# A change to a kernel

A Trainium2 kernel in raw Bass for eight cores. Each change is traced through the code before it is run; then its result is given, and at the end why.

## The inputs

From the reference program:

~~~python
D_MODEL = 1024
BATCH = 1
SEQ = 1024
DEPTH = 1
CHUNK = 64
LEFT_CHUNKS = 8
BAND_CHUNKS = LEFT_CHUNKS + 1
BAND = BAND_CHUNKS * CHUNK
MAX_REL = 128
N_REL = (CHUNK - 1) + MAX_REL + 1
CONV_WIDTH = D_MODEL // 2
CONV_KERNEL = 31
ATT_HEADS = 8
ATT_HEAD_DIM = 64
ATT_WIDTH = ATT_HEADS * ATT_HEAD_DIM
MEM_LEN = 256
MEM_HEADS = 4
MEM_HEAD_DIM = 128
MEM_WIDTH = MEM_HEADS * MEM_HEAD_DIM
N_BRANCHES = 3
D_FF = 2816
EPS = 1e-6
MASK_VALUE = -1e30
COL_CONV = 2 * CONV_WIDTH
COL_ATT = 3 * ATT_WIDTH
COL_MEM = MEM_WIDTH
COL_GATE = N_BRANCHES * D_MODEL
IN_COLS = COL_CONV + COL_ATT + COL_MEM + COL_GATE
kernel_name = "chunk_causal_hybrid_conformer_block"
_drawn_inputs = setup_inputs
def setup_inputs(seed: int = 0) -> dict:
    key = jax.random.key(seed)
    ks = jax.random.split(key, 24)
    L = DEPTH
    def nrm(k, shape, scale):
        return jax.random.normal(k, shape, jnp.float32) * scale
    def gain(k, shape):
        return 1.0 + nrm(k, shape, 0.05)
    return {
        "x": nrm(ks[0], (BATCH, SEQ, D_MODEL), 1.0),
        "mem": nrm(ks[1], (BATCH, MEM_LEN, D_MODEL), 1.0),
        "ffn1_norm": gain(ks[2], (L, D_MODEL)),
        "ffn1_w_up": nrm(ks[3], (L, D_MODEL, 2 * D_FF), D_MODEL ** -0.5),
        "ffn1_w_down": nrm(ks[4], (L, D_FF, D_MODEL), D_FF ** -0.5),
        "mix_norm": gain(ks[5], (L, D_MODEL)),
        "mem_norm": gain(ks[6], (L, D_MODEL)),
        "w_in": nrm(ks[7], (L, D_MODEL, IN_COLS), D_MODEL ** -0.5),
        "b_gate": nrm(ks[8], (L, N_BRANCHES * D_MODEL), 0.1),
        "conv_dw_w": nrm(ks[9], (L, CONV_KERNEL, CONV_WIDTH), CONV_KERNEL ** -0.5),
        "conv_dw_b": nrm(ks[10], (L, CONV_WIDTH), 0.02),
        "conv_ln_g": gain(ks[11], (L, CONV_WIDTH)),
        "conv_ln_b": nrm(ks[12], (L, CONV_WIDTH), 0.02),
        "conv_w_pw": nrm(ks[13], (L, CONV_WIDTH, D_MODEL), CONV_WIDTH ** -0.5),
        "att_rel_bias": nrm(ks[14], (L, ATT_HEADS, N_REL), 0.5),
        "att_w_o": nrm(ks[15], (L, ATT_WIDTH, D_MODEL), ATT_WIDTH ** -0.5),
        "mem_w_kv": nrm(ks[16], (L, D_MODEL, 2 * MEM_WIDTH), D_MODEL ** -0.5),
        "mem_w_o": nrm(ks[17], (L, MEM_WIDTH, D_MODEL), MEM_WIDTH ** -0.5),
        "w_out": nrm(ks[18], (L, D_MODEL, D_MODEL), D_MODEL ** -0.5),
        "ffn2_norm": gain(ks[19], (L, D_MODEL)),
        "ffn2_w_up": nrm(ks[20], (L, D_MODEL, 2 * D_FF), D_MODEL ** -0.5),
        "ffn2_w_down": nrm(ks[21], (L, D_FF, D_MODEL), D_FF ** -0.5),
        "final_norm": gain(ks[22], (D_MODEL,)),
    }
def setup_inputs(seed=0):
    import zlib
    import numpy as np
    out = dict(_drawn_inputs(seed))
    spreads = {}
    factors = {'mix_norm': 2.825,
     'mem_norm': 8.0,
     'b_gate': 4.669,
     'conv_dw_b': 15.666,
     'conv_ln_g': 10.698,
     'conv_ln_b': 29.339,
     'ffn2_norm': 3.012}
    for name, (base, spread) in spreads.items():
        noise = np.random.default_rng([zlib.crc32(name.encode()), seed]).standard_normal(out[name].shape)
        drawn = base * np.exp(spread * noise) if base else spread * noise
        out[name] = __import__('jax').numpy.asarray(drawn.astype(out[name].dtype))
    for name, factor in factors.items():
        out[name] = (out[name] * factor).astype(out[name].dtype)
    return out
~~~

## The kernel

This version passes the check below. Parts that the changes do not touch are left out, as marked.

~~~python
from contextlib import ExitStack
import concourse.bass as bass
from concourse import mybir
F32 = mybir.dt.float32
F32R = mybir.dt.float32r
ALU = mybir.AluOpType
ACT = mybir.ActivationFunctionType
AX = mybir.AxisListType
CORES = 8
P = 128
SEQ = 1024
OWN = SEQ // CORES
CHUNK = 64
BACK = 8 * CHUNK
LOC = BACK + OWN
HN = LOC // 2
LT = LOC // P
D = 1024
KT = D // P
D_FF = 2816
GROUPS = D_FF // (2 * P)
CONV = 512
CT = CONV // P
# ... lines 24 to 36 left out
BANK = 512
# ... lines 38 to 40 left out
TAP_AT = HALO - (TAPS - 1)
UNIT = 1024
# ... lines 43 to 52 left out
U_OUT = U_MIX + 12
U_FFN2 = U_OUT + 8
UNITS = U_FFN2 + 6 * GROUPS
# ... lines 56 to 61 stand in the diff
PIECE = UNIT // 2
SUMS = 4
WEIGHT_SUMS = (((1, 0), "add", (1, 1)), ((1, 1),), ((0, 0), "add", (0, 1)), ((0, 0),),
               ((0, 0), "add", (1, 1)), ((1, 0), "subtract", (0, 0)), ((0, 1), "subtract", (1, 1)))
ROW_SUMS = (((0, 0),), ((1, 0), "subtract", (0, 0)), ((1, 1),), ((0, 1), "subtract", (1, 1)),
            ((0, 0), "add", (1, 1)), ((0, 1), "add", (0, 0)), ((1, 0), "add", (1, 1)))
# ... lines 68 to 78 left out
for _g in range(1, GROUPS):
    STEPS += [("up", _g, j) for j in range(UPS)] + [("down", _g - 1, d) for d in range(KT)]
STEPS += [("down", GROUPS - 1, d) for d in range(KT)]
ALL_PIECES = [(kind, g, 2 * (i // 4) + h if kind == "down" else i) for kind, g, i in STEPS
              if kind == "up" or i % 4 == 0 for h in range(2 if kind == "down" else 1)]
WARM_UP = 12
# ... lines 85 to 92 stand in the diff
N_PAR = C_LNB + CT
MEM_AT = tuple(range(2, 2 + KT))
MEM_ITEMS = MH // 2
# ... lines 96 to 100 left out
MIX_BANK = (1, 2, 0, 3, 4, 5)
# ... lines 102 to 107 left out
def down_unit(base, g, c):
    return base + (6 * g + 8 + c if g < GROUPS - 1 else 6 * g + 4 + c)
# ... lines 110 to 142 left out
def program(nc, a, y_out):
    bias_rows = nc.dram_tensor("bias_rows", (HEADS, P, LOC), F32, kind="Internal").ap()
    with ExitStack() as ctx:
        def sem(name):
            return ctx.enter_context(nc.semaphore(name))
        at = [(nc.sbuf_base + 31) // 32 * 32]
        def size(shape):
            n = 4
            for s in shape[1:]:
                n *= s
            return (n + 31) // 32 * 32
        def place(name, shape, dt, offset):
            return nc.alloc_sbuf_tensor_at(name, shape, dt, offset=offset)
        def fixed(name, shape, dt=F32):
            o = at[0]
            at[0] += size(shape)
            assert at[0] <= nc.sbuf_usable_end
            return place(name, shape, dt, o)
        def region(n):
            o = at[0]
            at[0] += n
            assert at[0] <= nc.sbuf_usable_end
            here = [o]
            def inside(name, shape, dt=F32):
                t = place(name, shape, dt, here[0])
                here[0] += size(shape)
                assert here[0] <= o + n, name
                return t
            def again():
                here[0] = o
                return inside
            return again
        params = fixed("params", [P, N_PAR])
        ones = fixed("ones", [P, P])
        ident = fixed("ident", [P, P])
        eps = fixed("eps", [P, 1])
# ... lines 179 to 185 stand in the diff
        into = raw_region()
        into("f_raw", [P, F_RAW, UNIT])
        mem_tok = into("mem_tok", [P, MT, D])
        hi_region, lo_region = region(size([P, CUT, UNIT])), region(size([P, CUT, UNIT]))
        w_hi = hi_region()("w_hi", [P, CUT, UNIT], F32R)
        w_lo = lo_region()("w_lo", [P, CUT, UNIT], F32R)
        into = hi_region()
        f_hi, sums_a = into("f_hi", [P, F_CUT, PIECE], F32R), into("sums_a", [P, SUMS // 2, PIECE])
        into = lo_region()
# ... lines 195 to 200 left out
        into = h_region()
        s_hi = into("s_hi", [P, STRASSEN, KT // 2, HN], F32R)
        s_lo = into("s_lo", [P, STRASSEN, KT // 2, HN], F32R)
        into = h_region()
        h_hi, h_lo = into("h_hi", [P, KT, LOC], F32R), into("h_lo", [P, KT, LOC], F32R)
        gates = into("gates", [P, 3 * D])
        x_tok = into("x_tok", [P, D])
        g_ffn2, g_fin = into("g_ffn2", [P, D]), into("g_fin", [P, D])
# ... lines 209 to 217 stand in the diff
        qt, mqt = into("qt", [P, PAIRS, P]), into("mqt", [P, MH, P])
        glu_sig = into("glu_sig", [P, 2, CROWS])
        conv = into("conv", [P, CT, P])
        conv_tok = into("conv_tok", [P, CONV])
        om_hi, om_lo = into("om_hi", [P, MH, P], F32R), into("om_lo", [P, MH, P], F32R)
        into = x_region()
        into("before_conv", [P, 4 * BANK + CT * CROWS])
        bias_2 = into("bias_2", [P, LOC])
        into = x_region()
# ... lines 227 to 241 left out
        gained = place("gained", [P, KT, LOC], F32, both_hid_at)
        vals = hid_regions[0]()("vals", [P, LT, BANK])
        keys = hid_regions[1]()("keys", [P, PAIRS, LOC])
        into = hid_regions[1]()
        yt = into("yt", [P, KT // 2, P])
        yt_hi, yt_lo = into("yt_hi", [P, KT // 2, P], F32R), into("yt_lo", [P, KT // 2, P], F32R)
        into = hid_regions[0]()
        y, y_part, h2 = into("y", [P, D]), into("y_part", [P, BANK]), into("h2", [P, D])
        junk = hid_regions[0]()("junk", [P, D])
        act_region = region(4 * size([P, LOC]))
        into = act_region()
        up_gate, up_value = into("up_gate", [P, 2, LOC]), into("up_value", [P, 2, LOC])
        into = act_region()
        sq_sum, std, rstd = into("sq_sum", [P, LOC]), into("std", [P, LOC]), into("rstd", [P, LOC])
        into = act_region()
        squared = [into(f"squared{i}", [P, 2, LOC]) for i in range(2)]
        diagonal = act_region()("diagonal", [P, LOC])
        into = act_region()
        bias, probs = into("bias", [P, 2, LOC]), into("probs", [P, 2, LOC])
        into = act_region()
# ... lines 262 to 264 left out
        into = memt_region()
# ... lines 266 to 268 left out
        into = memt_region()
        pt = [into(f"pt{i}", [P, 2, LOC]) for i in range(2)]
        o_hi, o_lo = into("o_hi", [P, PAIRS, P], F32R), into("o_lo", [P, PAIRS, P], F32R)
        into = memt_region()
        hid2 = into("hid2", [P, 2, 2 * P])
        hid2t_hi = into("hid2t_hi", [P, 2, 2, P], F32R)
        hid2t_lo = into("hid2t_lo", [P, 2, 2, P], F32R)
        out = into("out", [P, D])
        ps = ctx.enter_context(nc.psum_tensor("ps", [P, 8 * BANK], F32))
        ps_banks = ps[:].rearrange("p (b c) -> p b c", b=8)
        def bank(b):
            return ps[:, b * BANK:(b + 1) * BANK]
        def halves(b):
            return ps_banks[:, b:b + 2, 0:HN]
        def split(t):
            return t.rearrange("p (i c) -> p i c", i=2)
# ... lines 285 to 293 stand in the diff
        gate_scaled, value_scaled = sem("gate_scaled"), sem("value_scaled")
        row_sum_done, s_hi_done, s_lo_done = sem("row_sum_done"), sem("s_hi_done"), sem("s_lo_done")
        mem_loaded, gates_loaded, mask_loaded, gains_loaded = (
            sem("mem_loaded"), sem("gates_loaded"), sem("mask_loaded"), sem("gains_loaded"))
        bias_loaded = [sem(f"bias_loaded{i}") for i in range(BIASES)]
        rows_stored, y_stored = sem("rows_stored"), sem("y_stored")
        sq_done, sum_done, total_done, std_done = sem("sq_done"), sem("sum_done"), sem("total_done"), sem("std_done")
        row_rcp_done, spread_done, rstd_spread = sem("row_rcp_done"), sem("spread_done"), sem("rstd_spread")
        rstd_done, scaled_done, h_hi_done, h_lo_done = (
            sem("rstd_done"), sem("scaled_done"), sem("h_hi_done"), sem("h_lo_done"))
        first_done, add_done = sem("first_done"), sem("add_done")
        silu_done, prod_done, hid_hi_done, hid_lo_done = (
            sem("silu_done"), sem("prod_done"), sem("hid_hi_done"), sem("hid_lo_done"))
        hid_lo_first = sem("hid_lo_first")
        down_done, acc_done = sem("down_done"), sem("acc_done")
        mem_sq_done, mem_std_done, mem_rstd_done, mem_scaled = (
            sem("mem_sq_done"), sem("mem_std_done"), sem("mem_rstd_done"), sem("mem_scaled"))
        mem_hi_done, mem_lo_done = sem("mem_hi_done"), sem("mem_lo_done")
        mk_out, mv_out, k_out, v_out = sem("mk_out"), sem("mv_out"), sem("k_out"), sem("v_out")
        x_turned, x_tok_done = sem("x_turned"), sem("x_tok_done")
        glu_sig_done, conv_in_done, tap_done, conv_turned = (
            sem("glu_sig_done"), sem("conv_in_done"), sem("tap_done"), sem("conv_turned"))
        ln_sum_done, ln_mean_done, ln_sq_done, ln_std_done = (
            sem("ln_sum_done"), sem("ln_mean_done"), sem("ln_sq_done"), sem("ln_std_done"))
        ln_rstd_done, ln_done, ln_turned, ct_done = (
            sem("ln_rstd_done"), sem("ln_done"), sem("ln_turned"), sem("ct_done"))
        ct_hi_done, ct_lo_done = sem("ct_hi_done"), sem("ct_lo_done")
        q_out, q_turned, qt_out = sem("q_out"), sem("q_turned"), sem("qt_out")
        bias_masked, qk_done, max_done, exp_done = sem("bias_masked"), sem("qk_done"), sem("max_done"), sem("exp_done")
        rcp_done, norm_done, p_turned, pt_out = sem("rcp_done"), sem("norm_done"), sem("p_turned"), sem("pt_out")
        pv_done, o_hi_done, o_lo_done = sem("pv_done"), sem("o_hi_done"), sem("o_lo_done")
        logits_done, sig_done, y_part_done, y_done = (
            sem("logits_done"), sem("sig_done"), sem("y_part_done"), sem("y_done"))
        y_turned, yt_done, yt_hi_done, yt_lo_done = (
            sem("y_turned"), sem("yt_done"), sem("yt_hi_done"), sem("yt_lo_done"))
        res_done, res_sq_done, res_sum_done, res_std_done, res_rstd_done = (
            sem("res_done"), sem("res_sq_done"), sem("res_sum_done"), sem("res_std_done"), sem("res_rstd_done"))
        h2_done, h2_turned, h2t_hi_done, h2t_lo_done = (
            sem("h2_done"), sem("h2_turned"), sem("h2t_hi_done"), sem("h2t_lo_done"))
# ... lines 333 to 340 stand in the diff
            i = raw_slot(u)[0]
            return in_two(w_raw[:, i, :]) if i < RAW else w_wide[:, 2 * (i - RAW):2 * (i - RAW) + 2, 0:PIECE]
        def lo_wait(engine, u):
# ... lines 344 to 391 left out
            ops.tensor_tensor(hid_lo[g % 2][:, t, :], hidden(g, t), hid_hi[g % 2][:, t, :].bitcast(F32),
                              ALU.subtract).then_inc(done, 1)
        block = ctx.enter_context(nc.Block())
# ... lines 395 to 401 stand in the diff
                elif kind == "up":
                    part, tile = i % 2, 1 - i // 2
                    sp.wait_ge(f_sum_done, sum_index(g, UPS - 2 + part) + 1)
                    sp.wait_ge(f_lo_done, piece_up(g, 2 * (3 if tile else 2) + part) + 1)
                else:
                    sp.wait_ge(f_lo_done, piece_down(g, i, 1) + 1)
            f_units = {}
# ... lines 409 to 419 stand in the diff
                if f >= F_RAW:
                    unit_used(*f_units[f - F_RAW])
                sp.dma_start(w_raw[:, f % F_RAW, :], a["weights"][f]).then_inc(w_loaded[f % F_RAW], 16)
            for u in range(UNITS):
                if U_WIDE <= u < U_MIX + 2 * RAW:
                    sp.wait_ge(w_used, U_GATE + (u - U_WIDE) * 3 // 4)
                slot, before = raw_slot(u)
                if before is not None and is_cut(before):
                    lo_wait(sp, before)
                elif before is not None:
                    sp.wait_ge(w_used, before + 1)
                elif slot < F_RAW:
                    unit_used(*f_units[F_UNITS - F_RAW + slot])
                elif slot < RAW:
# ... lines 434 to 440 stand in the diff
            nc.gpsimd.memset(eps[:], EPS).then_inc(const_ready, 1)
            nc.gpsimd.memset(ones[:], 1.0).then_inc(const_ready, 1)
            nc.gpsimd.memset(ident[:], 0.0).then_inc(const_ready, 1)
# ... lines 444 to 446 left out
            hidden_at = {piece_up(g + 1, 1): g for g in range(1, GROUPS - 1)}
# ... lines 448 to 457 left out
        def _(pe):
            def step(dst, stationary, moving, start, stop):
                (sh, sl), (mh, ml) = stationary, moving
                nc.tensor.matmul(dst, sh, mh, start=start, stop=False)
                nc.tensor.matmul(dst, sh, ml, start=False, stop=False)
                return nc.tensor.matmul(dst, sl, mh, start=False, stop=stop)
            def both(hi, lo, *at):
                return hi[at], lo[at]
            ALL = slice(None)
            def weight(u, at_col, width):
                s = (ALL, u % CUT, slice(at_col, at_col + width))
                return both(w_hi, w_lo, *s)
# ... lines 470 to 479 left out
            def spread_factors():
                pe.wait_ge(spread_done, 1)
                for r in range(LT):
                    to = 6 * BANK + r * P
# ... lines 484 to 491 left out
            def up_direct(n):
# ... lines 493 to 497 left out
                for k in range(KT):
                    if (n, k) == (4, 2):
                        row_totals()
                    elif (n, k) == (5, 2):
                        spread_factors()
                    mm = nc.tensor.matmul(bank(n)[:, 0:HN], w_raw[:, s, k * P:(k + 1) * P],
                                          gained[:, k, half * HN:(half + 1) * HN], start=k == 0, stop=k == KT - 1)
# ... lines 505 to 512 stand in the diff
                        mm = nc.tensor.matmul(bank(2 * s + half)[:, 0:HN], w_raw[:, s, k * P:(k + 1) * P],
                                              gained[:, k, half * HN:(half + 1) * HN], start=k == 0, stop=k == KT - 1)
                    return mm
                for k in range(KT):
                    pe.wait_ge(gained_done[k // (KT // 2)], k % (KT // 2) + 1)
                    mm = meet(0, k)
                    if k == KT - 1:
                        mm.then_inc(direct_done, 2)
# ... lines 521 to 524 left out
                mm.then_inc(direct_done, 2)
            def up(g, j):
# ... lines 527 to 529 left out
                elif j < 4 and g == 1:
                    pe.wait_ge(direct_out, j + 1)
# ... lines 532 to 723 left out
            def turn_probs(n):
# ... lines 725 to 729 left out
                for i in range(2 * MT if n < MEM_ITEMS else LT):
                    to = 5 * BANK + i * P
                    mm = nc.tensor.transpose(ps[:, to:to + P], probs[:, n % 2, i * P:(i + 1) * P], ident[:])
                mm.then_inc(p_turned, 1)
            def values(n):
                m, _ = probs_of(n)
                at_col = m % 2 * 2 * P
# ... lines 737 to 807 left out
            for n, (c, j) in enumerate(OUT_ORDER):
# ... lines 809 to 827 left out
                mm.then_inc(w_used, 1)
            def up2(g, js):
                for j in js:
# ... lines 831 to 840 left out
                    mm.then_inc(w_used, 1)
# ... lines 842 to 849 left out
            def down2(g):
                pe.wait_ge(hid2t_lo_done, g + 1)
                for c in range(2):
                    if g == GROUPS - 2 and c == 1:
# ... lines 854 to 859 stand in the diff
                    mm.then_inc(w_used, 1)
            up2(0, range(2))
            turn_res(1)
            up2(1, range(2))
            up2(0, range(2, 4))
            for g in range(GROUPS):
                if 0 < g < GROUPS - 1:
                    up2(g + 1, range(2))
                elif g == 0:
# ... lines 869 to 874 left out
        def _(act):
            cut_to = [0]
            def split_hi(n):
                for u in filter(is_cut, range(cut_to[0], min(n, UNITS))):
                    act.wait_ge(w_loaded[raw_slot(u)[0]], 16 * raw_count(u))
                    if u >= CUT:
                        act.wait_ge(w_used, cut_before(u) + 1)
# ... lines 882 to 885 left out
            def after(u):
                split_hi(u + CUT)
                act.wait_ge(w_used, u + 1)
            def copy(dst, src, done, scale=1.0):
                nc.scalar.activation(dst, src, ACT.Copy, scale=scale).then_inc(done, 1)
            def first_squares(i):
                for k in (2 * i, 2 * i + 1):
                    act.wait_ge(x_loaded[k], 16)
                if i >= 2:
                    act.wait_ge(squared_added, i - 1)
                nc.scalar.activation(squared[min(i, 1)][:], x[:, 2 * i:2 * i + 2, :],
                                     ACT.Square).then_inc(squared_done, 1)
            def squares(k):
                if k >= 4:
                    act.wait_ge(sum_done, max(k - 4, 1))
                nc.scalar.activation(sq[:, k % 4, :], x[:, k, :], ACT.Square).then_inc(sq_done, 1)
            def row_deviation():
                act.wait_ge(total_done, 1)
                totals = bank(7)[:, 0:LT * TOTAL_COLS].rearrange("p (r c) -> p r c", r=LT)
                nc.scalar.activation(rowcol[:, 0, :], totals[:, :, 0], ACT.Sqrt, bias=eps[:],
                                     scale=1.0 / D).then_inc(std_done, 1)
            def deviation():
                act.wait_ge(total_done, 2)
                nc.scalar.activation(split(std[:]), halves(0), ACT.Sqrt, bias=eps[:],
                                     scale=1.0 / D).then_inc(std_done, 1)
            def round_rows(i):
                half, k = 1 - i // KT, i % KT
                act.wait_ge(scaled_done, i + 1)
# ... lines 914 to 921 stand in the diff
            def round_pieces(n):
                for p in range(pieces_cut[0], min(n, len(ALL_PIECES))):
                    src, q, f = whole_piece(p)
# ... lines 925 to 932 left out
            def begin_results(g, j):
# ... lines 934 to 936 left out
                for tile, half, sign in FIRST[j // 2]:
                    e = nc.scalar.activation(result(j % 2, tile, half), bank(j % 4)[:, 0:HN], ACT.Copy,
                                             scale=sign)
# ... lines 940 to 948 left out
                rows_rounded[0] += count
            first_squares(0)
# ... lines 951 to 957 stand in the diff
            load_table(ACT.Silu)
            round_rows_1(2)
            act.wait_ge(rstd_spread, 1)
            copy(rstd1[:], ps[:, 6 * BANK:6 * BANK + LOC], rstd_done)
            round_pieces(4)
            round_rows_1(2)
            def memory_squares():
                act.wait_ge(mem_loaded, 16)
                for m in range(MT):
                    e = nc.scalar.activation(mem_sq[:, m, :], mem_tok[:, m, :], ACT.Square,
                                             accum_out=mcol[:, 0, m:m + 1])
                e.then_inc(mem_sq_done, 1)
                act.wait_ge(mem_sq_done, 1)
                nc.scalar.activation(mcol[:, 1, :], mcol[:, 0, :], ACT.Sqrt, bias=eps[:],
                                     scale=1.0 / D).then_inc(mem_std_done, 1)
            def round_memory(k):
                act.wait_ge(acc_done, KT * MEM_AT[k] + 5 + 1)
                nc.scalar.activation(mem_hi[:, k, :].rearrange("p (m c) -> p m c", m=MT),
                                     ps_banks[:, 6:6 + MT, HN:HN + P], ACT.Identity,
                                     scale=params[:, C_MEM + k:C_MEM + k + 1]).then_inc(mem_hi_done, 1)
            def gate_silu(g, t):
                if g == 0:
                    act.wait_ge(direct_out, DIRECT.index((2 * (1 - t), 1)) + 1)
# ... lines 981 to 1077 left out
            nc.scalar.activation(ct[:].rearrange("p t c -> p (t c)"), bank(1), ACT.Square, bias=lcol[:, 1:2],
                                 accum_out=lcol[:, 2:3]).then_inc(ln_sq_done, 1)
            act.wait_ge(ln_sq_done, 1)
            nc.scalar.activation(lcol[:, 3:4], lcol[:, 2:3], ACT.Sqrt, bias=eps[:],
                                 scale=1.0 / CONV).then_inc(ln_std_done, 1)
# ... lines 1083 to 1085 left out
            for t in range(CT):
                nc.scalar.activation(ct[:, t, :], bank(2)[:, t * P:(t + 1) * P], ACT.Silu,
                                     scale=params[:, C_LNG + t:C_LNG + t + 1],
                                     bias=params[:, C_LNB + t:C_LNB + t + 1]).then_inc(ct_done, 1)
            act.wait_ge(ct_done, CT)
            copy(ct_hi[:], ct[:], ct_hi_done)
            def exps(n):
                c = 2 * (n % 2)
                act.wait_ge(max_done, n + 1)
                if n < MEM_ITEMS:
                    for e in range(2):
                        i = nc.scalar.activation(probs[:, n % 2, e * MEM:(e + 1) * MEM],
                                                 bank(3)[:, e * MEM:(e + 1) * MEM], ACT.Exp,
                                                 bias=stat[:, 0, c + e:c + e + 1],
                                                 accum_out=stat[:, 1, c + e:c + e + 1])
                    i.then_inc(exp_done, 1)
                else:
                    nc.scalar.activation(probs[:, n % 2, :], probs[:, n % 2, :], ACT.Exp, scale=-1.0,
                                         bias=stat[:, 0, c:c + 1], accum_out=stat[:, 1, c:c + 1]).then_inc(exp_done, 1)
# ... lines 1105 to 1160 left out
            def own_square(n, c):
                act.wait_ge(res_done, 2 * n + c + 1)
                s = slice(c * BANK, (c + 1) * BANK)
                nc.scalar.activation(junk[:, s], x_tok[:, s], ACT.Square,
                                     accum_out=xcol[:, n, c:c + 1]).then_inc(res_sq_done, 1)
            def own_deviation(n):
                act.wait_ge(res_sum_done, n + 1)
                act.wait_ge(res_sq_done, 2 * n + 2)
                nc.scalar.activation(xcol[:, n, 3:4], xcol[:, n, 1:2], ACT.Sqrt, bias=xcol[:, n, 2:3],
                                     scale=1.0 / D).then_inc(res_std_done, 1)
# ... lines 1171 to 1184 left out
            def round_hidden(g):
                act.wait_ge(hid2_turned, g + 1)
                if g >= 2:
                    act.wait_ge(w_used, down_unit(U_FFN2, g - 2, 1) + 1)
                copy(hid2t_hi[:, g % 2, :, :].rearrange("p i c -> p (i c)"), bank(6 + g % 2)[:, 0:2 * P],
                     hid2t_hi_done)
            for g in range(GROUPS):
# ... lines 1192 to 1194 left out
                if g == 0:
                    split_hi(U_FFN2 + 8)
                    act.wait_ge(w_used, up2_unit(g, 3) + 1)
# ... lines 1198 to 1203 left out
                nc.scalar.activation(silu2[:, g % 2, :], bank(2 + g % 2)[:, 0:2 * P], ACT.Silu,
                                     scale=xcol[:, 0, 4:5]).then_inc(silu2_done, 1)
            split_hi(UNITS - 1)
# ... lines 1207 to 1218 stand in the diff
        @block.vector
        def _(dve):
            cut_to = [0]
            def split_lo(n):
                for u in range(cut_to[0], min(n, UNITS)):
# ... lines 1224 to 1228 left out
            def add_squares(k):
# ... lines 1230 to 1234 left out
                nc.vector.tensor_tensor(sq_sum[:], sq[:, 0, :] if k == 1 else sq_sum[:], sq[:, k % 4, :],
                                        ALU.add).then_inc(sum_done, 1)
            def normalise():
                for half in (1, 0):
                    s = slice(half * HN, (half + 1) * HN)
                    if half == 1:
                        dve.wait_ge(params_loaded, 16)
# ... lines 1242 to 1244 left out
                    for k in range(KT + 1):
                        i = (1 - half) * KT + k
                        if k < KT:
                            nc.vector.scalar_tensor_tensor(
                                out=scaled[half][:, k, :], in0=x[:, k, s], scalar=params[:, C_MIX + k:C_MIX + k + 1],
                                in1=rstd[:, s], op0=ALU.mult, op1=ALU.mult).then_inc(scaled_done, 1)
# ... lines 1251 to 1285 left out
            def add_results(g, j):
                m, part = j // 2, j % 2
                dve.wait_ge(f_used, piece_up(g, j) + 1)
                for e, block_at in enumerate(ADDED[m]):
# ... lines 1290 to 1296 left out
                    nc.vector.tensor_tensor(c, c, bank(j % 4)[:, 0:HN],
                                            ALU.subtract if m in SUBTRACTED else ALU.add).then_inc(add_done, 1)
            def scale_result(g, part, t):
                dve.wait_ge(add_done, add_index(g, 2 * (6 - t) + part + 1, 0))
                c = results[part][:, t, :]
                nc.vector.tensor_tensor(c, c, rstd1[:], ALU.mult).then_inc((gate_scaled, value_scaled)[part], 1)
            def hidden_product(g, t):
                n = 2 * g + (1 - t) + 1
                dve.wait_ge(silu_done, n)
                if g == 0:
                    dve.wait_ge(direct_out, DIRECT.index((2 * (1 - t) + 1, 1)) + 1)
# ... lines 1308 to 1314 left out
                nc.vector.tensor_tensor(hidden(g, t), up_value[:, t, :], up_gate[:, t, :],
                                        ALU.mult).then_inc(prod_done, 1)
            rows_cut = [0]
            def own_row_lo(count):
                for m, chunk in ROWS_AT[rows_cut[0]:rows_cut[0] + count]:
                    rows_cut[0] += 1
                    dve.wait_ge(s_hi_done, rows_cut[0])
                    s = slice(2 * chunk, 2 * chunk + 2)
# ... lines 1323 to 1329 stand in the diff
                dve.wait_ge(squared_done, i + 1)
                if i >= 2:
                    dve.wait_ge(squared_added, i - 1)
                nc.vector.tensor_tensor(to[:], to[:], other[:], ALU.add).then_inc(squared_added, 1)
            def end_first_squares():
                dve.wait_ge(squared_added, KT // 2 - 1)
                nc.vector.tensor_tensor(rstd1[:], squared[0][:, 0, :], squared[0][:, 1, :],
                                        ALU.add).then_inc(squared_added, 1)
            def take_direct(n):
                s, half = DIRECT[n]
                dve.wait_ge(direct_done, n + 1)
                nc.vector.tensor_tensor(result(s % 2, 1 - s // 2, half), bank(n)[:, 0:HN],
                                        rstd1[:, half * HN:(half + 1) * HN], ALU.mult).then_inc(direct_out, 1)
# ... lines 1343 to 1350 left out
            def scale_memory():
# ... lines 1352 to 1354 left out
                for m in range(MT):
                    nc.vector.tensor_scalar(mem_tok[:, m, :], mem_tok[:, m, :], mcol[:, 2, m:m + 1], None,
                                            ALU.mult).then_inc(mem_scaled, 1)
            def cut_memory(k):
                dve.wait_ge(mem_hi_done, k + 1)
                nc.vector.scalar_tensor_tensor(
                    out=mem_lo[:, k, :].rearrange("p (m c) -> p m c", m=MT), in0=ps_banks[:, 6:6 + MT, HN:HN + P],
                    scalar=params[:, C_MEM + k:C_MEM + k + 1],
                    in1=mem_hi[:, k, :].bitcast(F32).rearrange("p (m c) -> p m c", m=MT),
                    op0=ALU.mult, op1=ALU.subtract).then_inc(mem_lo_done, 1)
            def add_down(g, d):
                down_wait(dve, g, d)
                if g > 0:
# ... lines 1368 to 1374 stand in the diff
            own_row_lo(1)
            gain_rows(2)
            own_row_lo(1)
# ... lines 1378 to 1446 left out
            def taps(count, tiles):
                while count and any(len(n) < TAPS for n in taps_of[:tiles]):
                    for t in range(tiles):
# ... lines 1450 to 1452 left out
                        src, dst = conv_in[:, t, TAP_AT + tap:TAP_AT + tap + P], conv[:, t, :]
# ... lines 1454 to 1567 left out
            def mix(i):
                s = slice(MIX[i][1] * BANK, (MIX[i][1] + 1) * BANK)
                sig, src = gates[:, gate_cols(i)], bank(MIX_BANK[i])
# ... lines 1571 to 1606 left out
            def own_factor(n):
                dve.wait_ge(res_std_done, n + 1)
                nc.vector.reciprocal(xcol[:, n, 4:5], xcol[:, n, 3:4]).then_inc(res_rstd_done, 1)
                dve.wait_ge(res_rstd_done, n + 1)
            def own_partial(n):
                dve.wait_ge(res_sq_done, 2 * n + 1)
                nc.vector.tensor_scalar(xcol[:, n, 2:3], xcol[:, n, 0:1], 1.0 / D, EPS, ALU.mult,
                                        ALU.add).then_inc(res_sum_done, 1)
# ... lines 1615 to 1628 left out
            for g in range(GROUPS):
# ... lines 1630 to 1632 left out
                split_lo(up2_unit(g, 3) + CUT if g > 0 else U_FFN2 + 8)
# ... lines 1634 to 1636 left out
                nc.vector.scalar_tensor_tensor(out=hid2[:, g % 2, :], in0=bank(2 + g % 2)[:, 2 * P:4 * P],
                                               scalar=xcol[:, 0, 4:5], in1=silu2[:, g % 2, :], op0=ALU.mult,
                                               op1=ALU.mult).then_inc(prod2_done, 1)
# ... lines 1640 to 1656 stand in the diff
        w = np.asarray(w)
        r, c = w.shape
        b = w.reshape(r // rows, rows // P, P, c // width, width)
        return b.transpose(0, 3, 2, 1, 4).reshape(r // rows, c // width, P, rows // P * width)
    def stationary(w):
        return list(cut(w, D, P)[0])
# ... lines 1663 to 1698 left out
    assert len(units) == F_UNITS + UNITS
    return np.stack(units)
def kernel(**inputs):
    import numpy as np
    import concourse.bacc as bacc
    from concourse.bass_utils import run_bass_kernel_spmd
    inputs = {k: np.asarray(v) for k, v in inputs.items()}
# ... lines 1706 to 1712 stand in the diff
    rel_ext = np.concatenate([np.repeat(rel[:, -1:], LOC - MAX_REL, axis=1), rel[:, -2::-1],
                              np.repeat(rel[:, :1], EXT - LOC + MAX_REL - (REL - 1), axis=1)], axis=1)
    shared = {
        "mem_in": np.ascontiguousarray(inputs["mem"][0].reshape(MT, P, D).transpose(1, 0, 2)),
        "weights": stream(inputs),
        "params": np.ascontiguousarray(params),
        "rel_ext": np.ascontiguousarray(rel_ext),
# ... lines 1720 to 1723 left out
    x_all = np.concatenate([np.zeros((BACK, D), inputs["x"].dtype), inputs["x"][0]], axis=0)
    query, key = np.arange(OWN)[:, None], np.arange(LOC)[None, :]
    band = (key >= query // CHUNK * CHUNK) & (key < query // CHUNK * CHUNK + BACK + CHUNK)
    in_maps = []
    for core in range(CORES):
# ... lines 1729 to 1735 stand in the diff
    nc = bacc.Bacc("TRN2", target_bir_lowering=False, num_devices=CORES)
    whole = ("rel_ext", "b_gate", "ffn2_norm", "final_norm")
    args = {}
# ... lines 1739 to 1741 left out
    y = nc.dram_tensor("y_out", (OWN, D), F32, kind="ExternalOutput").ap()
# ... lines 1743 to 1745 left out
~~~

## The check

Each version is built for the chip and then run in the instruction-level simulator with its race detector on. The run must end, and the outputs must be finite and agree with the reference within bounds. A version can fail by a data race, a semaphore race, a deadlock, NaN or inf, wrong values, a read of memory that it has not written, or a refusal by the build. The simulator fills memory that was never written with NaN and refuses most reads of bytes that still belong to an earlier tile. The race detector takes semaphore waits and drains, with what follows from them, as order. Queue order serves between TensorE's matmuls and transposes, except in the row-tile case below; on another engine it does not order a compute instruction's write after an earlier compute instruction's read, whatever the distance. It also counts as data races, when nothing orders them, two engines on one PSUM bank and 32-partition quadrant, reads included; two matmuls from different row tiles of one tiling mode into one bank and quadrant; and two Pool instructions in which different Q7 cores both read or both write the same 16 partitions, the cores being counted from each operand's start partition. A wait on an engine's compute instruction covers its earlier compute instructions. Most reads of SBUF or PSUM bytes last written under another tensor's name are refused, padding included.

## Change 1, to the kernel above

~~~diff
--- before.py
+++ after.py
@@ -56,6 +56,8 @@
 RAW = 8
 CUT = 4
 TOTAL_COLS = 4
+LAST = BANK // 2
+ON_DVE = 640
 U_WIDE = U_GATE + RAW
 F_RAW = 6
 F_CUT = 6
@@ -85,8 +87,8 @@
 SUM_AHEAD = 4
 ROWS_AT = ((0, 0), (5, 0), (0, 1), (5, 1), (2, 0), (2, 1), (1, 0), (1, 1), (3, 0), (3, 1), (4, 0), (4, 1), (6, 0), (6, 1))
 TWO_ROWS = [m for m, chunk in ROWS_AT if len(ROW_SUMS[m]) > 1 and chunk == 0]
-C_FFN1, C_MIX, C_MEM = 0, KT, 2 * KT
-C_DW = 3 * KT
+C_MIX, C_MEM = 0, KT
+C_DW = 2 * KT
 C_DWB = C_DW + CT * TAPS
 C_LNG = C_DWB + CT
 C_LNB = C_LNG + CT
@@ -179,7 +181,7 @@
         stat = fixed("stat", [P, 3, 4])
         mcol = fixed("mcol", [P, 3, MT])
         lcol = fixed("lcol", [P, 5])
-        xcol = fixed("xcol", [P, 2, 5])
+        xcol = fixed("xcol", [P, 2, 7])
         rowcol = fixed("rowcol", [P, 2, LT])
         raw_region = region(size([P, RAW, UNIT]))
         w_raw = raw_region()("w_raw", [P, RAW, UNIT])
@@ -209,9 +211,10 @@
         mk = into("mk", [P, MH, MEM])
         mv = (into("mv_0", [P, BANK]), mv_1)
         w_wide = h_region()("w_wide", [P, 2 * KT, LOC])
-        x_region = region(size([P, KT, LOC]))
+        x_region = region(size([P, KT]) + size([P, KT, LOC]))
         into = x_region()
-        x = into("x", [P, KT, LOC])
+        x_gain = into("x_gain", [P, KT + KT * LOC])
+        gain, x = x_gain[:, 0:KT], x_gain[:, KT:KT + KT * LOC].rearrange("p (k c) -> p k c", k=KT)
         into = x_region()
         q_tok, mq_tok = into("q_tok", [P, BANK]), into("mq_tok", [P, BANK])
         conv_in = into("conv_in", [P, CT, CROWS])
@@ -285,9 +288,9 @@
         w_loaded = [sem(f"w_loaded{i}") for i in range(2 * RAW)]
         w_hi_done, w_lo_pool, w_lo_dve, w_used = sem("w_hi_done"), sem("w_lo_pool"), sem("w_lo_dve"), sem("w_used")
         const_ready, ident_ready, params_loaded = sem("const_ready"), sem("ident_ready"), sem("params_loaded")
-        gain_loaded, direct_done, direct_out = sem("gain_loaded"), sem("direct_done"), sem("direct_out")
+        direct_done, direct_out = sem("direct_done"), sem("direct_out")
         x_loaded = [sem(f"x_loaded{k}") for k in range(KT)]
-        first_loaded = [sem("first_loaded0"), sem("first_loaded1")]
+        first_loaded = [[sem(f"first_loaded{s}{i}") for i in range(2)] for s in range(2)]
         f_sum_done, f_hi_done, f_lo_done, f_used = sem("f_sum_done"), sem("f_hi_done"), sem("f_lo_done"), sem("f_used")
         gained_done = [sem("gained_done0"), sem("gained_done1")]
         squared_done, squared_added = sem("squared_done"), sem("squared_added")
@@ -333,8 +336,10 @@
         silu2_done, prod2_done, hid2_turned, hid2t_hi_done, hid2t_lo_done = (
             sem("silu2_done"), sem("prod2_done"), sem("hid2_turned"), sem("hid2t_hi_done"), sem("hid2t_lo_done"))
         gained_out, out_done, out_done_act = sem("gained_out"), sem("out_done"), sem("out_done_act")
+        last_half = sem("last_half")
         def bias_of(h):
             return bias_2[:] if h % BIASES == 2 else bias[:, h % BIASES, :]
+        LAST_PIECES = ((slice(0, BANK), 0), (slice(BANK, BANK + LAST), 1), (slice(BANK + LAST, D), 5))
         def in_two(t):
             return t.rearrange("p (i c) -> p i c", i=2)
         def raw(u):
@@ -395,7 +400,10 @@
         @block.sync
         def _(sp):
             def load_rows(k):
-                sp.dma_start(x[:, k, :], a["x_in"][k]).then_inc(x_loaded[k], 16)
+                if k == 0:
+                    sp.dma_start(x_gain[:, 0:KT + LOC], a["first_in"]).then_inc(x_loaded[0], 16)
+                else:
+                    sp.dma_start(x[:, k, :], a["x_in"][k - 1]).then_inc(x_loaded[k], 16)
             def unit_used(kind, g, i):
                 if kind == "up" and g == 0:
                     sp.wait_ge(direct_done, DIRECT.index((i, 1)) + 1)
@@ -409,11 +417,17 @@
             for g in range(GROUPS):
                 f_units.update({up_unit(0, g, s): ("up", g, s) for s in range(4)})
                 f_units.update({down_unit(0, g, c): ("down", g, c) for c in range(2)})
+            def load_first(s, i):
+                cols = slice(i * PIECE // 2, (i + 1) * PIECE // 2)
+                sp.dma_start(w_raw[:, s, cols], a["weights"][s][:, cols]).then_inc(first_loaded[s][i], 16)
             for k in range(KT):
                 load_rows(k)
                 if k < 2:
-                    sp.dma_start(w_raw[:, k, 0:PIECE], a["weights"][k][:, 0:PIECE]).then_inc(first_loaded[k], 16)
-                elif 3 <= k < 5:
+                    load_first(k, 0)
+                elif k == 2:
+                    load_first(0, 1)
+                    load_first(1, 1)
+                elif k < 5:
                     sp.dma_start(w_raw[:, k - 3, PIECE:UNIT],
                                  a["weights"][k - 3][:, PIECE:UNIT]).then_inc(w_loaded[k - 3], 16)
             for f in range(2, F_UNITS):
@@ -434,7 +448,7 @@
                     sp.wait_ge(mem_lo_done, KT)
                 sp.dma_start(raw(u), in_two(a["weights"][F_UNITS + u])).then_inc(w_loaded[slot], 16)
             sp.wait_ge(out_done, 1)
-            sp.dma_start(y_out[:, 0:BANK], out[:, 0:BANK]).then_inc(y_stored, 16)
+            sp.dma_start(y_out[:, 0:ON_DVE], out[:, 0:ON_DVE]).then_inc(y_stored, 16)
             sp.wait_ge(y_stored, 32)
         @block.gpsimd
         def _(pool):
@@ -505,8 +519,8 @@
                 mm.then_inc(direct_done, 1)
             def up_first():
                 def meet(s, k):
-                    if k == 0:
-                        pe.wait_ge(first_loaded[s], 16)
+                    if k in (0, 2):
+                        pe.wait_ge(first_loaded[s][k // 2], 16)
                     elif k == KT // 2:
                         f_raw_wait(pe, s)
                     for half in range(2):
@@ -854,6 +868,15 @@
                         turn_hidden(g + 1)
                     u = down_unit(U_FFN2, g, c)
                     lo_wait(pe, u)
+                    if u == UNITS - 1:
+                        for to in (0, LAST):
+                            for i in range(2):
+                                mm = step(bank(c)[:, to:to + LAST], both(hid2t_hi, hid2t_lo, ALL, g % 2, i),
+                                          weight(u, i * BANK + to, LAST), False, to > 0 and i == 1)
+                            if to == 0:
+                                mm.then_inc(last_half, 1)
+                        mm.then_inc(w_used, 1)
+                        continue
                     for i in range(2):
                         mm = step(bank(c), both(hid2t_hi, hid2t_lo, ALL, g % 2, i), weight(u, i * BANK, BANK),
                                   g == 0 and i == 0, g == GROUPS - 1 and i == 1)
@@ -914,8 +937,6 @@
                 copy(h_hi[:, k, half * HN:(half + 1) * HN], scaled[half][:, k, :], h_hi_done)
             def load_table(function):
                 nc.scalar.activation(spare[:], eps[:], function)
-            gain = slice(C_FFN1, C_FFN1 + KT)
-            act.dma_start(params[:, gain], a["params"][:, gain]).then_inc(gain_loaded, 16)
             act.wait_ge(const_ready, 3)
             load_table(ACT.Sqrt)
             pieces_cut = [0]
@@ -951,7 +972,7 @@
             round_rows_1(4)
             first_squares(1)
             first_squares(2)
-            act.dma_start(params[:, KT:N_PAR], a["params"][:, KT:N_PAR]).then_inc(params_loaded, 16)
+            act.dma_start(params[:], a["params"]).then_inc(params_loaded, 16)
             first_squares(3)
             round_rows_1(4)
             row_deviation()
@@ -1207,12 +1228,17 @@
             round_hidden(GROUPS - 1)
             split_hi(UNITS)
             load_table(ACT.Sqrt)
-            for c in range(2):
-                own_square(1, c)
-            own_deviation(1)
-            act.wait_ge(gained_out, 2)
+            for i, (s, at_col) in enumerate(LAST_PIECES):
+                act.wait_ge(res_done, 2 + i + 1)
+                nc.scalar.activation(junk[:, s], x_tok[:, s], ACT.Square,
+                                     accum_out=xcol[:, 1, at_col:at_col + 1]).then_inc(res_sq_done, 1)
+            act.wait_ge(res_sum_done, 3)
+            act.wait_ge(res_sq_done, 2 + len(LAST_PIECES))
+            nc.scalar.activation(xcol[:, 1, 3:4], xcol[:, 1, 5:6], ACT.Sqrt, bias=xcol[:, 1, 6:7],
+                                 scale=1.0 / D).then_inc(res_std_done, 1)
+            act.wait_ge(gained_out, len(LAST_PIECES))
             act.wait_ge(res_rstd_done, 2)
-            s = slice(BANK, 2 * BANK)
+            s = slice(ON_DVE, D)
             copy(out[:, s], out[:, s], out_done_act, scale=xcol[:, 1, 4:5])
             act.wait_ge(out_done_act, 1)
             act.dma_start(y_out[:, s], out[:, s]).then_inc(y_stored, 16)
@@ -1323,7 +1349,7 @@
                     cut(s_lo[:, m, s, :], whole_rows(m, chunk), s_hi[:, m, s, :], s_lo_done)
             def gain_rows(k):
                 dve.wait_ge(x_loaded[k], 16)
-                nc.vector.tensor_scalar(gained[:, k, :], x[:, k, :], params[:, C_FFN1 + k:C_FFN1 + k + 1], None,
+                nc.vector.tensor_scalar(gained[:, k, :], x[:, k, :], gain[:, k:k + 1], None,
                                         ALU.mult).then_inc(gained_done[k // (KT // 2)], 1)
             def add_first_squares(i):
                 to, other = squared
@@ -1368,7 +1394,6 @@
                     dve.wait_ge(acc_done, KT * (g - 1) + d + 1)
                 nc.vector.scalar_tensor_tensor(out=split(x[:, d, :]), in0=halves(2 * ((d + 2) % 4)), scalar=0.5,
                                                in1=split(x[:, d, :]), op0=ALU.mult, op1=ALU.add).then_inc(acc_done, 1)
-            dve.wait_ge(gain_loaded, 16)
             gain_rows(0)
             gain_rows(1)
             sum_rows(5, range(1))
@@ -1640,17 +1665,25 @@
             split_lo(UNITS - 1)
             cut_hidden(GROUPS - 1)
             split_lo(UNITS)
-            for c in range(2):
-                s = slice(c * BANK, (c + 1) * BANK)
-                dve.wait_ge(w_used, down_unit(U_FFN2, GROUPS - 1, c) + 1)
-                nc.vector.scalar_tensor_tensor(out=x_tok[:, s], in0=bank(c), scalar=0.5, in1=x_tok[:, s], op0=ALU.mult,
+            for i, (s, at_col) in enumerate(LAST_PIECES):
+                if i == 1:
+                    dve.wait_ge(last_half, 1)
+                else:
+                    dve.wait_ge(w_used, UNITS - 1 + i // 2)
+                nc.vector.scalar_tensor_tensor(out=x_tok[:, s], in0=ps[:, s], scalar=0.5, in1=x_tok[:, s], op0=ALU.mult,
                                                op1=ALU.add).then_inc(res_done, 1)
-                dve.wait_ge(res_done, 2 + c + 1)
+                dve.wait_ge(res_done, 2 + i + 1)
                 nc.vector.tensor_tensor(out[:, s], x_tok[:, s], g_fin[:, s], ALU.mult).then_inc(gained_out, 1)
-                if c == 0:
+                if i == 0:
                     own_partial(1)
+                elif i == 1:
+                    dve.wait_ge(res_sum_done, 2)
+                    dve.wait_ge(res_sq_done, 4)
+                    nc.vector.scalar_tensor_tensor(out=xcol[:, 1, 6:7], in0=xcol[:, 1, 1:2], scalar=1.0 / D,
+                                                   in1=xcol[:, 1, 2:3], op0=ALU.mult, op1=ALU.add).then_inc(res_sum_done, 1)
             own_factor(1)
-            nc.vector.tensor_scalar(out[:, 0:BANK], out[:, 0:BANK], xcol[:, 1, 4:5], None, ALU.mult).then_inc(out_done, 1)
+            nc.vector.tensor_scalar(out[:, 0:ON_DVE], out[:, 0:ON_DVE], xcol[:, 1, 4:5], None,
+                                    ALU.mult).then_inc(out_done, 1)
 def stream(inputs):
     import numpy as np
     def cut(w, rows, width):
@@ -1706,7 +1739,7 @@
     def columns(v):
         return v.reshape(-1, P).T
     params = np.concatenate(
-        [columns(inputs[n].reshape(-1)) for n in ("ffn1_norm", "mix_norm", "mem_norm")]
+        [columns(inputs[n].reshape(-1)) for n in ("mix_norm", "mem_norm")]
         + [inputs["conv_dw_w"][0].reshape(TAPS, CT, P).transpose(2, 1, 0).reshape(P, CT * TAPS)]
         + [columns(inputs[n][0]) for n in ("conv_dw_b", "conv_ln_g", "conv_ln_b")], axis=1)
     rel = inputs["att_rel_bias"][0]
@@ -1729,7 +1762,8 @@
         local = x_all[core * OWN:core * OWN + LOC]
         seen = band & (key + core * OWN >= BACK)
         in_maps.append({
-            "x_in": np.ascontiguousarray(local.T).reshape(KT, P, LOC),
+            "first_in": np.concatenate([columns(inputs["ffn1_norm"].reshape(-1)), local.T[0:P]], axis=1),
+            "x_in": np.ascontiguousarray(local.T[P:]).reshape(KT - 1, P, LOC),
             "mask": np.where(seen, np.float32(0), np.float32(NEG)).astype(np.float32),
             **shared,
         })
~~~

### Trace

1. The hunks in order.
- `LAST = 256` and `ON_DVE = 640` are added.
- `C_FFN1` leaves `params`, so `C_MIX, C_MEM = 0, 8` and `C_DW = 16`.
- `xcol` grows from 5 to 7 columns.
- `x` becomes a view inside a new tensor `x_gain`, with `gain` in front of it.
- `gain_loaded` goes, `first_loaded` becomes a 2 by 2 list, and `last_half` and `LAST_PIECES` are new.
- `load_rows(0)` loads `first_in`, and later k take `x_in[k - 1]`. `load_first` splits the first two half units into quarters.
- The last output DMA on SP covers columns 0:640.
- PE `meet` waits at k 0 and 2. PE `down2` splits unit `UNITS - 1` into two column halves of bank 1.
- ACT loses the gain DMA and loads all of `params` at once.
- ACT's tail takes three squares, a new bias column and the output slice 640:1024.
- DVE `gain_rows` uses `gain` and drops its wait. DVE's tail takes three pieces.
- The host's `params`, `first_in` and `x_in` follow.

2. Params and the host. `C_MIX = 0` matches a concatenation that begins with mix_norm (8 columns), then mem_norm (8), then conv_dw_w at 16 = `2 * KT`. `first_in` is 8 + 640 = 648 columns and its destination `x_gain[:, 0:KT + LOC]` is 648. `x_in` holds local.T rows from 128 up as 7 blocks, so block `k - 1` is rows 128k to 128k+127. The values agree.

3. Space and names. `size([P, KT])` is 32 bytes and `size([P, KT, LOC])` is 20480. `x_gain` takes 4 * 5128 = 20512, which is exactly the region. `xcol` goes from 40 to 56 bytes, both padded to 64. Growth is at most 32 bytes, less what `params` gives back. All reads of `x` and `gain` use tensor `x_gain`, the same name that the DMAs write, so the name rule is met.

4. Is `gain` present before `gain_rows(0)`? That function waits `x_loaded[0]` to 16, and one DMA carries both gain and row block 0. `gain_rows(k)` for larger k follows this wait on the same DVE stream. The two inputs of the `tensor_scalar` both start at partition 0. The removed `dve.wait_ge(gain_loaded, 16)` leaves no printed user of the semaphore.

5. Are the first units loaded before PE reads them? `load_first(s, 0)` fills columns 0:256, which is k = 0 and 1. `load_first(s, 1)` fills 256:512, which is k = 2 and 3. `meet` waits `first_loaded[s][0]` at k = 0 and `first_loaded[s][1]` at k = 2, then `f_raw_wait` at k = 4. Each semaphore has a single DMA, so 16 means landed. SP's loop issues halves 512:1024 at k = 3 and 4 into slots 0 and 1. This closes. The body of `f_raw_wait` is left out, but its call is unchanged.

6. The params DMA. ACT now loads all of `params` into bytes that nobody had written before, and DVE's `normalise` waits `params_loaded`. The first-use region no longer holds the ffn1 gain, and the printed `gain_rows` no longer reads `params`.

7. PE tail indices. `down_unit(U_FFN2, 10, 1)` = U_FFN2 + 60 + 4 + 1 = U_FFN2 + 65, and `UNITS` = U_FFN2 + 66, so the branch is taken exactly once, at g = 10, c = 1. The weight columns are `i * 512 + to`, width 256: 0, 512 for `to` = 0 and 256, 768 for `to` = 256. Each half gets i = 0 and 1 with three matmuls each and `start=False`, adding onto the earlier groups' sums. Only the very last matmul carries stop, which changes nothing on the chip by the Trainium skill's PSUM page. The values are right.

8. What orders DVE against the two halves? The PE issues, on `bank(1)`:
- six matmuls into `bank(c)[:, 0:256]`, the last with `.then_inc(last_half, 1)`;
- six matmuls into `bank(c)[:, 256:512]`, the last with `.then_inc(w_used, 1)`.

DVE at i = 0 waits `w_used` to `UNITS - 1` and reads `ps[:, 0:512]`, bank 0. PE is then in bank 1, so the banks differ.

DVE at i = 1 waits `last_half` to 1 and runs `scalar_tensor_tensor` with `in0=ps[:, s]`, s = 512:768. That is columns 0:256 of bank 1, on all 128 partitions. Meanwhile the PE's second six matmuls write columns 256:512 of the same bank 1, on the same 128 partitions. The bytes are disjoint, but is the bank? `BANK` is 512 fp32, so 512:1024 is one bank.

9. Could another wait separate them? Before piece 1's read, DVE waits `w_used` at `UNITS - 1`, which is unit UNITS-2 and earlier than both halves. It then waits `res_done` 3 and, in `own_partial(1)`, `res_sq_done` 3, which ACT raises from piece 0. None comes from the second half. The PE has no wait between the halves: the loop over `to` calls only `step`. DVE's `wait_ge(w_used, UNITS)` stands at i = 2, after the piece 1 read. Thus the PE writes and the DVE read are unordered both ways. The Trainium skill's page on PSUM says that a semaphore must guard by bank and quadrant, not by address, and that a TensorE write beside a VectorE read of disjoint columns of one bank still collides. The check's detector counts this pair as a data race.

10. The rest of the tail. ACT's `res_sq_done` counts are 3, 4 and 5 for pieces 0, 1 and 2, into columns 0, 1 and 5. DVE waits 4, then forms column 6 = col1/D + (col0/D + EPS), raising `res_sum_done` to 3. ACT waits 3 and 5, then takes sqrt(col5/D + col6). The sum is whole. `own_factor(1)` waits `res_std_done` 2. No wait cycle appears: DVE's wait for 4 needs only piece 1's `res_done`, already raised.

11. Output. DVE scales 0:640 after the reciprocal's wait, which covers its own earlier `gained_out` writes. ACT waits `gained_out` 3 and scales 640:1024, disjoint from DVE's part. SP stores 0:640 after `out_done`, ACT stores 640:1024 after `out_done_act`, and `y_stored` reaches 32. All 1024 columns are stored once.

12. Weighing. Loads, indices, counts and values close on printed lines. One fault remains: the piece 1 read of bank 1 under `last_half` alone, beside the PE's second-half writes to bank 1. No semaphore edge orders them on any schedule. Nothing earlier in the run is seen to fail, so the forecast is a PSUM bank conflict reported as a data race.

Verdict before the run: it fails with a data race (chance of passing: 4 in 100).

### Result

The version failed with a data race.

~~~text
PsumBankConflict: PSUM bank conflict (core 0): DVE READ(ps) and the earlier PE WRITE(ps) both use PSUM bank 1, partitions 0-31, and nothing orders them: the earlier instruction is PE instruction #4208 and engine DVE is only synchronized with PE instructions through #4202.
Prior Instruction I-5999 :  PE Matmult out=[dt.float32@ps_set+768:[[4096, 128], [1, 256]]] in=[dt.float32r@w_hi_61_set+1792:[[4096, 128], [1, 256]], dt.float32r@hid2t_lo_142_set+128:[[512, 128], [1, 128]]] start_tensor_calc=False stop_tensor_calc=True tile_size=(128, 128) tile_position=(0, 0)  update:S[w_used]++1
Current Instruction I-9743 : DVE TensorScalarPtr wait:S[last_half]>=1 out=[dt.float32@x_tok_76_set+512:[[1024, 128], [1, 256]]] in=[dt.float32@ps_set+512:[[4096, 128], [1, 256]], 0.5, dt.float32@x_tok_76_set+512:[[1024, 128], [1, 256]]] op0=AluOpType.mult reverse0=False op1=AluOpType.add reverse1=False apply_transpose=False is_tensor_scalar_addr=False is_scalar_tensor_tensor=True is_tensor_tensor_scan=False negate_second_output=False  update:S[res_done]++1
~~~

## Trying a fix

Steps 8 and 9 found this fault: DVE's piece 1 read of `ps` at 512, released by `last_half`, meets the final PE write at `ps` 768, the one that raises `w_used`. PE #4208 is that write; the wait covers only through #4202. The second column half needs another bank.

~~~diff
--- before.py
+++ after.py
@@ -872,6 +872,6 @@
                         for to in (0, LAST):
                             for i in range(2):
-                                mm = step(bank(c)[:, to:to + LAST], both(hid2t_hi, hid2t_lo, ALL, g % 2, i),
-                                          weight(u, i * BANK + to, LAST), False, to > 0 and i == 1)
+                                mm = step(bank(7 if to else c)[:, to:to + LAST], both(hid2t_hi, hid2t_lo, ALL, g % 2, i),
+                                          weight(u, i * BANK + to, LAST), to > 0 and i == 0, i == 1)
                             if to == 0:
                                 mm.then_inc(last_half, 1)
@@ -1670,6 +1670,11 @@
                     dve.wait_ge(last_half, 1)
                 else:
+                    if i == 2:
+                        nc.vector.scalar_tensor_tensor(out=x_tok[:, s], in0=ps[:, s], scalar=0.5, in1=x_tok[:, s],
+                                                       op0=ALU.mult, op1=ALU.add).then_inc(last_half, 1)
+                        dve.wait_ge(last_half, 2)
                     dve.wait_ge(w_used, UNITS - 1 + i // 2)
-                nc.vector.scalar_tensor_tensor(out=x_tok[:, s], in0=ps[:, s], scalar=0.5, in1=x_tok[:, s], op0=ALU.mult,
+                src = bank(7)[:, LAST:BANK] if i == 2 else ps[:, s]
+                nc.vector.scalar_tensor_tensor(out=x_tok[:, s], in0=src, scalar=0.5, in1=x_tok[:, s], op0=ALU.mult,
                                                op1=ALU.add).then_inc(res_done, 1)
                 dve.wait_ge(res_done, 2 + i + 1)
~~~

After `last_half` the PE writes only bank 7, so both DVE reads of bank 1 are free of it. Bank 7 starts a fresh sum; the earlier groups' sum is added to `x_tok` first, ordered by `last_half` 2. The group 10 `hid2t_lo_done` wait likely covers every earlier bank 7 reader, since `cut_hidden` is left out. `res_done` keeps its counts. The remaining risk is an unseen user of bank 7. Chance of passing: 88 in 100.

The patched version passed the check.

The run confirms that the patched version passes; it was not run on a chip. The patch cures the fault and keeps the overlap, at the cost of one more DVE add. "The second column half needs another bank" says too much: waiting `w_used` to `UNITS` at piece 1 would also order the pair, giving up that overlap. That bank 7 was free rested on left-out `cut_hidden`, a guess the run did not contradict.

## Why change 1 failed

By the Trainium skill's PSUM page, two engines are kept apart by bank and quadrant, not by address. A chip can be harmed: that page measured TensorE writes overlapping VectorE reads in one bank, disjoint columns included, as raising an error, with colliding readers mostly getting wrong data. Before the change, `dve.wait_ge(w_used, down_unit(U_FFN2, GROUPS - 1, c) + 1)` came before each read of a whole bank.

The trace in hindsight. Steps 8 and 9 decided it, and both hold. Step 9's "unordered both ways" speaks of the second half's writes; the first half is ordered before the read by `last_half`.

Step 5 rested on the left-out body of `f_raw_wait`, and step 6 on readers not printed in full. The patched version keeps those changes and passes, so the check found no second fault behind the first. The size sum in step 3 (32 + 20480 = 20512) recounts correctly.

To carry over. When a matmul's output is split so that another engine can start on the first part, check that the parts lie in different PSUM banks (or quadrants), or that the later part's writes are ordered against the read, since a semaphore after the first part does not cover the PE's later writes to that bank.
